# A change to a kernel

A Trainium2 kernel in Tile. Each change is traced through the code before it is run; then its result is given, and at the end why.

## The inputs

From the reference program:

~~~python
D_MODEL = 1024
BATCH = 1
SEQ = 512
DEPTH = 2
DEC_BATCH = 1
DEC_SEQ = 32
PAST_LEN = 128
CHUNK = 64
EXPAND = 2
MIX_WIDTH = EXPAND * D_MODEL
N_A_LAYERS = DEPTH // 2
N_B_LAYERS = DEPTH - N_A_LAYERS
RWKV_HEAD = 64
RWKV_HEADS = MIX_WIDTH // RWKV_HEAD
DECAY_RANK = 64
ICLR_RANK = 64
SB_HEAD = 128
SB_HEADS = MIX_WIDTH // SB_HEAD
BLOCK_Q = 128
RMS_EPS = 1e-6
GN_EPS = 64e-5
L2_EPS = 1e-12
kernel_name = "yoco_rwkv7_stickbreaking_stream"
_drawn_inputs = setup_inputs
def setup_inputs(seed: int = 0) -> dict:
    key = jax.random.key(seed)
    ks = iter(jax.random.split(key, 48))
    f32 = jnp.float32
    nrm = lambda shape, s: jax.random.normal(next(ks), shape, f32) * s
    uni = lambda shape: jax.random.uniform(next(ks), shape, f32)
    D, E, NA, NB = D_MODEL, MIX_WIDTH, N_A_LAYERS, N_B_LAYERS
    return {
        'x_prompt': nrm((BATCH, SEQ, D), 1.0),
        'x_sample': nrm((DEC_BATCH, DEC_SEQ, D), 1.0),
        'cache_k': nrm((DEC_BATCH, PAST_LEN, SB_HEADS, SB_HEAD), 1.0),
        'cache_v': nrm((DEC_BATCH, PAST_LEN, SB_HEADS, SB_HEAD), 1.0),
        'state_wkv': nrm((NA, DEC_BATCH, RWKV_HEADS, RWKV_HEAD, RWKV_HEAD), RWKV_HEAD ** -0.5),
        'state_shift': nrm((NA, DEC_BATCH, D), 1.0),
        'c_prompt': nrm((BATCH, D), 1.0),
        'c_sample': nrm((DEC_BATCH, D), 1.0),
        'a_norm_g': 1.0 + nrm((NA, D), 0.05),
        'a_ada_w': nrm((NA, D, 3 * D), 0.5 * D ** -0.5),
        'a_ada_b': nrm((NA, 3 * D), 0.01),
        'a_w_in': nrm((NA, D, 4 * E), D ** -0.5),
        'a_mu_in': uni((NA, 4, D)),
        'a_mu_w': uni((NA, D)),
        'a_mu_a': uni((NA, D)),
        'a_w0': nrm((NA, E), 0.5),
        'a_w1': nrm((NA, D, DECAY_RANK), D ** -0.5),
        'a_w2': nrm((NA, DECAY_RANK, E), 0.5 * DECAY_RANK ** -0.5),
        'a_a0': nrm((NA, E), 0.5),
        'a_a1': nrm((NA, D, ICLR_RANK), D ** -0.5),
        'a_a2': nrm((NA, ICLR_RANK, E), 0.5 * ICLR_RANK ** -0.5),
        'a_k_k': 0.85 + nrm((NA, E), 0.05),
        'a_k_a': 1.0 + nrm((NA, E), 0.05),
        'a_r_k': nrm((NA, RWKV_HEADS, RWKV_HEAD), 0.1),
        'a_ln_g': 1.0 + nrm((NA, E), 0.05),
        'a_ln_b': nrm((NA, E), 0.01),
        'a_w_out': nrm((NA, E, D), E ** -0.5),
        'kv_norm_g': 1.0 + nrm((D,), 0.05),
        'kv_w': nrm((D, 2 * E), D ** -0.5),
        'k_gain': 1.0 + nrm((SB_HEAD,), 0.05),
        'b_norm_g': 1.0 + nrm((NB, D), 0.05),
        'b_ada_w': nrm((NB, D, 3 * D), 0.5 * D ** -0.5),
        'b_ada_b': nrm((NB, 3 * D), 0.01),
        'b_w_in': nrm((NB, D, 2 * E), D ** -0.5),
        'b_q_gain': 1.0 + nrm((NB, SB_HEAD), 0.05),
        'b_w_out': nrm((NB, E, D), E ** -0.5),
    }
def setup_inputs(seed=0):
    import zlib
    import numpy as np
    out = dict(_drawn_inputs(seed))
    spreads = {}
    factors = {'cache_k': 2.906,
     'a_ada_b': 2.883,
     'a_mu_w': 3.06,
     'a_ln_g': 3.761,
     'a_ln_b': 8.0,
     'b_norm_g': 4.578,
     'b_ada_b': 8.0,
     'b_q_gain': 8.0}
    for name, (base, spread) in spreads.items():
        noise = np.random.default_rng([zlib.crc32(name.encode()), seed]).standard_normal(out[name].shape)
        drawn = base * np.exp(spread * noise) if base else spread * noise
        out[name] = __import__('jax').numpy.asarray(drawn.astype(out[name].dtype))
    for name, factor in factors.items():
        out[name] = (out[name] * factor).astype(out[name].dtype)
    return out
~~~

## The kernel

This version passes the check below. Parts that the changes do not touch are left out, as marked.

~~~python
from contextlib import ExitStack
import numpy as np
import concourse.bass as bass
import concourse.tile as tile
from concourse import mybir
from concourse.masks import make_identity
from concourse._compat import with_exitstack
F32 = mybir.dt.float32
F32R = mybir.dt.float32r
BF16 = mybir.dt.bfloat16
AF = mybir.ActivationFunctionType
ALU = mybir.AluOpType
PSUM = bass.MemoryType.PSUM
DRAM = bass.MemoryType.DRAM
P = 128
D = 1024
E = 2048
NK = D // P
NE = E // P
SEQ = 512
DEC = 32
T = SEQ + DEC
HT = T // 2
C = 64
NCH = 9
# ... lines 26 to 31 left out
SHIFT = {
# ... lines 33 to 55 left out
    "A plan_lm prod 5": 0.0204,
    "A plan_lm prod 6": -0.0095,
    "A plan_lm turn 0": 0.0066,
    "A plan_lm turn 1": 0.005,
    "A plan_lm turn 2": 0.0066,
    "A plan_lm turn 3": 0.0066,
    "A plan_lm turn 4": 0.0066,
    "A plan_lm turn 5": -0.0111,
    "A plan_lm turn 6": 0.0066,
    "A plan_lm turn 7": 0.0066,
    "A plan_lm turn 8": 0.0066,
# ... lines 67 to 69 left out
    "A plan_m turn 0": 0.0064,
    "A plan_m turn 1": -0.0071,
    "A plan_proj quantum": -0.0107,
    "A plan_v tcopy 0": -0.0014,
    "A plan_v tcopy 4": -0.0036,
    "A plan_v tcopy 8": -0.0014,
# ... lines 76 to 80 left out
def tile_encoder(ctx: ExitStack, tc: tile.TileContext, i, o):
    nc = tc.nc
    V, A, G, TE, SY = nc.vector, nc.scalar, nc.gpsimd, nc.tensor, nc.sync
    const = ctx.enter_context(tc.tile_pool(name="const", bufs=1))
# ... lines 85 to 88 left out
    def auxt():
        return aux.tile([P, 512], F32, tag="aux", name="aux")
# ... lines 91 to 95 left out
    ident = const.tile([P, P], F32, name="ident")
    make_identity(nc, ident)
    identb = const.tile([P, P], BF16, name="identb")
    V.tensor_copy(identb, ident)
    ones = const.tile([P, P], F32, name="ones")
    G.memset(ones, 1.0)
    blk = const.tile([P, P], F32, name="blk")
    G.memset(blk, 0.0)
    G.memset(blk[0:64, 0:64], 1.0)
    G.memset(blk[64:128, 64:128], 1.0)
    cen = const.tile([P, P], F32, name="cen")
    V.scalar_tensor_tensor(cen, blk, -1.0 / 64, ident, ALU.mult, ALU.add)
# ... lines 108 to 111 left out
    epsgn = const.tile([P, 1], F32, name="epsgn")
    G.memset(epsgn, GN_EPS)
    cmask = const.tile([P, 2, C], F32, name="cmask")
    G.memset(cmask, 1.0)
    for hb in range(2):
        r = slice(64 * hb, 64 * hb + 64)
        G.affine_select(out=cmask[r, 0, :], in_=cmask[r, 0, :], compare_op=ALU.is_gt, fill=0.0,
                        base=0, pattern=[[1, C]], channel_multiplier=-1)
        G.affine_select(out=cmask[r, 1, :], in_=cmask[r, 1, :], compare_op=ALU.is_ge, fill=0.0,
                        base=0, pattern=[[1, C]], channel_multiplier=-1)
# ... lines 122 to 145 left out
    def rows_turn(tag):
        names, t, rows = vrows[tag]
        ps = auxt()
        TE.transpose(ps[:, :rows], t[:rows, :], ident[:rows, :rows])
# ... lines 150 to 161 left out
    def ada_turn(ps, out, bias, row, n0, gn):
        A.copy(row[0:32 * gn], ps[0:32 * gn])
        pt = auxt()
        for q in range(4):
            TE.transpose(pt[:, q * P:q * P + 32 * gn], row[0:32 * gn, q * P:(q + 1) * P], ident[0:32 * gn, 0:32 * gn])
        V.tensor_tensor(out[:, n0:n0 + 4 * gn, :].rearrange("p (j q) s -> p j q s", q=4),
                        pt.rearrange("p (q j r) -> p j q r", q=4, r=32)[:, 0:gn, :, 0:2],
                        bias[:, n0:n0 + 4 * gn].rearrange("p (j q) -> p j q", q=4).unsqueeze(3)
# ... lines 170 to 189 left out
    def wsplit(raw):
# ... lines 191 to 195 left out
        A.copy(hi, raw)
        (V if onV[0] else G).tensor_tensor(out=lo, in0=raw, in1=hi.bitcast(F32), op=ALU.subtract)
# ... lines 198 to 206 left out
    def proj(xparts, consume, cnt):
# ... lines 208 to 211 left out
        for half in range(2):
            ps = mmp.tile([P, 512], F32, tag="mm", name="mm")
            s = slice(half * HT, (half + 1) * HT)
# ... lines 215 to 226 left out
    for n in range(NE):
        wsrc.append(cols(w_in, 0, n))
    wsrc += [cols(w_in, E, 0), cols(w_in, E, 1)]
    for n in range(NE):
        wsrc += [cols(w_in, 2 * E, n)] + ([cols(w_in, E, n + 2)] if n + 2 < NE else [])
    for n in range(NE):
# ... lines 233 to 235 left out
    for n in range(NE):
        wsrc += [cols(kv_w, 0, n), cols(kv_w, E, n)]
        if n == 0:
            for j in range(NE):
# ... lines 240 to 243 left out
    def split(src, hi, lo):
        A.copy(hi, src)
        V.tensor_tensor(out=lo, in0=src, in1=hi.bitcast(F32), op=ALU.subtract)
    xT_d = dram.tile([P, NK, T], F32, name="xT_d")
    mz_d = dram.tile([P, NK, T], F32, name="mz_d")
    rca_d = dram.tile([NE, P, 3, T], F32, name="rca_d")
    y_d = dram.tile([NE, P, T], F32, name="y_d")
    sz_d = dram.tile([NE, P, T], F32, name="sz_d")
    xm_d = dram.tile([NK, P, T], F32, name="xm_d")
    halves = [slice(0, HT), slice(HT, T)]
# ... lines 254 to 257 left out
    xtok.append((p1b.tile([DEC, D], F32, tag="lrm", name="xts"), DEC))
    for n, (t, rows) in enumerate(xtok):
# ... lines 260 to 288 left out
    for n, (t, rows) in enumerate(xtok):
        junk = p1a.tile([P, D], F32, tag="sgat", name="junk", bufs=2)
        A.activation(junk[:rows], t, AF.Square, accum_out=ss[:rows, n:n + 1])
    A.activation(ss, ss, AF.Ln, bias=epsrms, scale=1.0 / D)
    A.activation(ss, ss, AF.Exp, scale=-0.5)
    pss = chp.tile([P, 512], F32, tag="ch", name="pss")
    for k in range(NK):
        ps = auxt()
        for n in range(4):
            TE.transpose(ps[:, n * P:(n + 1) * P], xtok[n][0][:, k * P:(k + 1) * P], ident)
        V.tensor_copy(xT[:, k, 0:SEQ], ps)
        TE.transpose(pss[:, k * DEC:(k + 1) * DEC], xtok[4][0][:, k * P:(k + 1) * P], ident[:DEC, :DEC])
    A.copy(xT[:, :, SEQ:T], pss[:, :NK * DEC].rearrange("p (k t) -> p k t", t=DEC))
# ... lines 302 to 307 left out
    for n, (_, rows) in enumerate(xtok):
        V.tensor_scalar(out=diag[:rows, n, 0:rows], in0=ident[:rows, 0:rows], scalar1=ss[:rows, n:n + 1], scalar2=None,
                        op0=ALU.mult)
    ps, pss = auxt(), auxt()
    for n, (_, rows) in enumerate(xtok):
        TE.matmul(ps[:, n * P:(n + 1) * P] if n < 4 else pss[:, 0:DEC], ones[:rows], diag[:rows, n, 0:rows],
                  start=True, stop=True)
    A.copy(rstd[:, 0:SEQ], ps)
    A.copy(rstd[:, SEQ:T], pss[:, 0:DEC])
# ... lines 317 to 331 left out
    rows_load([(n, v8(i[s]), 16) for n, s in (("w0", "a_w0"), ("a0", "a_a0"), ("k_k", "a_k_k"), ("k_a", "a_k_a"),
                                              ("ln_g", "a_ln_g"), ("ln_b", "a_ln_b"))]
# ... lines 334 to 341 left out
    hs, dxs = h[:, :, SEQ:T], dx[:, :, SEQ:T]
    V.tensor_tensor(hs, hs, s1A[:, :, 1:2].broadcast_to([P, NK, DEC]), ALU.mult)
    V.tensor_tensor(hs, hs, adaA[:, 0:NK, 1:2].broadcast_to([P, NK, DEC]), ALU.add)
    stS = vecs["state_shift"].unsqueeze(2)
    V.tensor_tensor(out=dxs[:, :, 0:1], in0=stS, in1=hs[:, :, 0:1], op=ALU.subtract)
    V.tensor_tensor(out=dxs[:, :, 1:DEC], in0=hs[:, :, 0:DEC - 1], in1=hs[:, :, 1:DEC], op=ALU.subtract)
    def mixed(j, k, hi, lo):
        t = p1b.tile([P, T], F32, tag="mixt", name="mixt", bufs=3)
        V.scalar_tensor_tensor(t, dx[:, k, :], vecs["mu"][:, j * NK + k:j * NK + k + 1], h[:, k, :], ALU.mult, ALU.add)
        A.copy(hi[:, k, :], t)
        V.tensor_tensor(out=lo[:, k, :], in0=t, in1=hi[:, k, :].bitcast(F32), op=ALU.subtract)
    def hmod(k):
        A.activation(h[:, k, 0:SEQ], h[:, k, 0:SEQ], AF.Identity, scale=s1A[:, k, 0:1], bias=adaA[:, k, 0:1])
        A.activation(dx[:, k, 0:1], h[:, k, 0:1], AF.Copy, scale=-1.0)
    xr = [p1a.tile([P, NK, T], F32R, name="xr" + n) for n in "hl"]
    low = p1a.tile([P, T], F32, name="low")
    pl, pr = [auxt(), auxt()], [mmp.tile([P, 512], F32, tag="mm", name="mm") for _ in range(2)]
    def quantum_r0(k):
        wh, wl = wready[0][k // KH]
        for half in range(2):
            for n, (a, b) in enumerate(((wh, xr[0]), (wh, xr[1]), (wl, xr[0]))):
# ... lines 363 to 365 left out
    for k in range(NK):
        if k + 1 < NK:
            hmod(k + 1)
        V.tensor_tensor(out=dx[:, k, 1:SEQ], in0=h[:, k, 0:SEQ - 1], in1=h[:, k, 1:SEQ], op=ALU.subtract)
        mixed(0, k, *xr)
        for half in range(2):
            for n, (w, x) in enumerate([(lr, h), (lrm, dx)]):
# ... lines 373 to 377 left out
    G.memset(m01.rearrange("p (c t) -> p c t", t=C)[:, :, 0:1], 0.0)
# ... lines 379 to 382 left out
    for half in range(2):
# ... lines 384 to 388 left out
    ka1 = const.tile([P, NE], F32, name="ka1")
    V.tensor_scalar(out=ka1, in0=vecs["k_a"], scalar1=-1.0, scalar2=1.0, op0=ALU.mult, op1=ALU.add)
    qg = const.tile([P, 1], F32, name="qg")
    V.tensor_scalar(out=qg, in0=vecs["q_gain"], scalar1=float(P ** -0.5), scalar2=None, op0=ALU.mult)
    qinit = const.tile([108, 11, 32], F32, name="qinit")
    def identity_rows():
        idd = dram.tile([33, 32], F32, name="idd")
        SY.dma_start(idd, ident[0:33, 0:32])
# ... lines 397 to 400 left out
    def last_rows():
        hl = p1b.tile([P, 2, NK], F32, name="hl")
        V.tensor_copy(hl[:, 0, :], h[:, :, SEQ - 1])
        V.tensor_copy(hl[:, 1, :], h[:, :, T - 1])
        ps = auxt()
        TE.transpose(ps[:16, :P], hl.rearrange("p s k -> p (s k)"), ident)
# ... lines 407 to 424 left out
    class wk:
        @staticmethod
        def tile(shape, dt, tag, name, bufs=1, of=None):
            late = tag in ("vs", "vu", "mt", "blkr", "sw", "s0", "xs", "sgc", "st", "yr", "ysq")
            if of is not None:
                late = late or of % bufs != 0
                tag, bufs = f"{tag}{of % bufs}", 1
            return pools["B" if late else "A"].tile(shape, dt, tag=tag, name=name, bufs=bufs)
    def f9(ap):
        return ap.rearrange("p (c t) -> p c t", t=C)
    nd_d = dram.tile([NE, 36, 32, 32], F32, name="nd_d")
    qd_d = dram.tile([NE, 36, 33, 32], F32, name="qd_d")
# ... lines 437 to 440 left out
    def at(t, fn, *args):
        names = fn.__qualname__.split(".<locals>.")[1:]
        name = names[-1]
        alike = name in ("row", "add", "quantum", "x", "u", "s") or (name == "y" and args != (8,))
        key = " ".join([layer[0]] + names + [str(a) for a in args if not alike])
        agenda.append((t + SHIFT.get(key, 0.0), len(agenda), fn, args))
# ... lines 447 to 460 left out
    def plan_proj(x, idx, t0, t1, evac):
        ps = [None, None]
        def quantum(half, k):
# ... lines 464 to 467 left out
            s = slice(half * HT, (half + 1) * HT)
            for n, (a, b) in enumerate(((wh, xh), (wh, xl), (wl, xh))):
                TE.matmul(ps[half][:, :HT], a[:, k % KH, :], b[:, k, s], start=k + n == 0,
                          stop=k == NK - 1 and n == 2)
        def done(half):
            evac(half, ps[half][:, :HT], slice(half * HT, (half + 1) * HT))
        dt = (t1 - t0) / (2 * NK)
        for half in range(2):
# ... lines 476 to 478 left out
    def plan_a(q):
        p, t0 = q.p, q.p
        col = lambda n: vecs[n][:, p:p + 1]
        halves = [slice(0, HT), slice(HT, T)]
        def load():
            q.rca = wk.tile([P, 3, TP], F32, tag="rca", name="rca")
# ... lines 485 to 488 left out
        def alloc():
            q.ks = wk.tile([P, TP], F32, tag="ks", name="ks")
            G.memset(q.ks[:, T:TP], 0.0)
        at(t0 - 0.5, alloc)
        plan_proj(xk, q.kw, *q.kslot, lambda half, ps, s: A.copy(q.ks[:, s], ps))
        def decays():
            q.gx = wk.tile([P, NCH, C + 1], F32, tag="gx", name="gx")
            G.memset(q.gx[:, :, 0:1], 1.0)
            A.activation(q.gx[:, :, 1:C + 1], f9(q.sg), AF.Exp, scale=-KAPPA)
        at(t0 - 0.36, decays)
        def decays2():
            A.activation(q.sg, q.sg, AF.Exp, scale=KAPPA)
            q.gc = wk.tile([P, NCH], F32, tag="gc", name="gc", bufs=4)
            G.tensor_copy(q.gc[:, 0:NCH - 1], q.gx[:, 0:NCH - 1, C])
            G.tensor_copy(q.gc[:, NCH - 1:NCH], q.gx[:, NCH - 1, DEC:DEC + 1])
        at(t0 - 0.32, decays2)
        def rscaled():
            V.tensor_tensor(out=q.ar[:, :, 1, :], in0=f9(q.r), in1=q.gx[:, :, 1:C + 1], op=ALU.mult)
        at(t0 + 0.17, rscaled)
        def rate():
            q.k2 = wk.tile([P, TP], F32, tag="k2", name="k2")
            A.activation(q.k2, q.a, AF.Identity, scale=col("k_a"), bias=ka1[:, p:p + 1])
        at(t0 - 0.18, rate)
        def square(half):
            s = halves[half]
            if half == 0:
                q.sq = wk.tile([P, TP], F32, tag="sq", name="sq")
                G.memset(q.sq[:, T:TP], 0.0)
            A.activation(q.sq[:, s], q.ks[:, s], AF.Square, scale=col("k_k"))
        at(t0 - 0.21, square, 0)
        at(t0 + 0.017, square, 1)
        ps = [None, None]
        def norm(half):
            ps[half] = auxt()
            TE.matmul(ps[half][:, :HT], blk, q.sq[:, halves[half]], start=True, stop=True)
        def rsq(half):
            s = halves[half]
            A.activation(q.sq[:, s], ps[half][:, :HT], AF.Ln, bias=epsl2)
            A.activation(q.sq[:, s], q.sq[:, s], AF.Exp, scale=-0.5)
        def kkn(half):
            s = halves[half]
            V.scalar_tensor_tensor(q.sq[:, s], q.ks[:, s], col("k_k"), q.sq[:, s], ALU.mult, ALU.mult)
        for half in range(2):
# ... lines 532 to 537 left out
        def keys():
            q.kb = wk.tile([P, NCH, 3, C], F32, tag="kb", name="kb")
            V.tensor_tensor(out=q.kb[:, :, 1, :], in0=f9(q.k2), in1=f9(q.sg), op=ALU.mult)
        at(t0 + 0.075, keys)
        def kka():
            q.kka = q.ks
            V.tensor_tensor(out=q.kka, in0=q.sq, in1=q.a, op=ALU.mult)
        at(t0 + 0.125, kka)
        def kscaled():
            q.ar = wk.tile([P, NCH, 2, C], F32, tag="ar", name="ar", bufs=3, of=q.p)
            V.tensor_tensor(q.ar[:, :, 0, :], f9(q.sq), q.gx[:, :, 0:C], ALU.mult)
        at(t0 + 0.14, kscaled)
        def mb(hd):
            hs = slice(64 * hd, 64 * hd + 64)
            V.scalar_tensor_tensor(q.kb[hs, :, 2 - 2 * hd, :], f9(q.kka)[hs], -1.0, f9(q.sg)[hs], ALU.mult, ALU.mult)
        at(t0 + 0.19, mb, 0)
        at(t0 + 0.215, mb, 1)
        def bonus():
            q.rk = wk.tile([P, T], F32, tag="rk", name="rk", bufs=2, of=q.p)
            V.tensor_tensor(out=q.rk, in0=q.r[:, 0:T], in1=q.k2[:, 0:T], op=ALU.mult)
        at(t0 + 0.32, bonus)
    def plan_lm(q):
        t0 = q.p
        def kw(c, hd):
            return q.kb[64 * hd:64 * hd + 64, c, 1 - hd:3 - hd].rearrange("p a t -> p (a t)")
        pp = {}
        def prod(c):
            if c == 0:
                q.lm = wk.tile([P, 2, NCH, 2, C], F32, tag="lm", name="lm", bufs=3, of=q.p)
            for hd in range(2):
                if c % 4 == 0:
                    pp[hd] = auxt()
                rr = slice(64 * hd, 64 * hd + 64)
                TE.matmul(pp[hd][:, c % 4 * P:(c % 4 + 1) * P], kw(c, hd),
                          q.ar[rr, c].rearrange("p a t -> p (a t)"), start=True, stop=True)
        def mask(c0, n, hd):
# ... lines 574 to 601 stand in the diff
        def nblock(hd, b):
            r0 = 64 * (1 - hd) + 32 * b
            return q.lm[r0:r0 + 32, hd, :, 0, 32 * b:32 * b + 32]
        def store(hd, b):
            m = (2 * hd + b) * NCH
            SY.dma_start(nd[m:m + NCH].rearrange("c s t -> s c t"), nblock(hd, b))
        def fetch(hd, b):
            m = (2 * hd + b) * NCH
            SY.dma_start(nblock(hd, b), qd[m:m + NCH, 0:32].rearrange("c s t -> s c t"))
        for hd in range(2):
            for b in range(2):
                at(t0 + 0.62, store, hd, b)
                at(t0 + 1.73, fetch, hd, b)
        def load(g):
            if g == 0:
                q.npt = wk.tile([108, 32, 32], F32, tag="npt", name="npt")
            SY.dma_start(q.npt[36 * g:36 * g + 36], nd)
        def out(g):
            SY.dma_start(qd.rearrange("m (i g) t -> g m i t", g=3)[g], q.qp[36 * g:36 * g + 36])
        for g in range(3):
            at(t0 + 0.70, load, g)
            at(t0 + 1.635, out, g)
        def init():
            q.qp = wk.tile([108, 11, 32], F32, tag="qp", name="qp")
            G.tensor_copy(q.qp, qinit)
        at(t0 + 0.78, init)
        def row(j):
            ni, nt = j // 3 + 1, 31 - j
            tmp = wk.tile([108, 11, 32], F32, tag="qtmp", name="qtmp")
            q.tt = tmp[:, 0:ni, 0:nt]
            G.tensor_tensor(q.tt, q.npt[:, j, j + 1:32].unsqueeze(1).broadcast_to([108, ni, nt]),
                            q.qp[:, 0:ni, j:j + 1].broadcast_to([108, ni, nt]), ALU.mult)
        def add(j):
            ni = j // 3 + 1
            G.tensor_tensor(q.qp[:, 0:ni, j + 1:32], q.qp[:, 0:ni, j + 1:32], q.tt, ALU.add)
# ... lines 637 to 640 left out
    def plan_m(q):
        t0 = q.p
        r1 = lambda hd: slice(64 * (1 - hd), 64 * (1 - hd) + 32)
        r2 = lambda hd: slice(64 * (1 - hd) + 32, 64 * (1 - hd) + 64)
        ps = {}
        def turn(hd):
            if hd == 0:
                q.mt = wk.tile([P, NCH, 32], F32, tag="mt", name="mt")
            V.transpose(q.mt[r1(hd)], q.lm[r1(hd), hd, :, 0, 0:32])
        def left():
            ps[0] = auxt()
            for c in range(NCH):
# ... lines 653 to 655 left out
        def lcopy(hd):
            A.copy(q.mt[r2(hd)].rearrange("p c t -> p (c t)"), ps[0][r2(hd), :32 * NCH])
        def right():
            ps[1] = auxt()
            for c in range(NCH):
# ... lines 661 to 663 left out
        def rcopy(hd):
            A.copy(q.lm[r1(hd), hd, :, 0, 32:64], ps[1][r1(hd), :32 * NCH].rearrange("p (m t) -> p m t", t=32))
        for hd in range(2):
            at(t0 + 1.86 + 0.015 * hd, turn, hd)
# ... lines 668 to 671 left out
    def plan_v(q):
        p, t0 = q.p, q.p + 1
        def evac(half, ps, s):
            if half == 0:
                q.vs = wk.tile([P, C + TP], F32, tag="vs", name="vs", bufs=3, of=q.p)
                G.memset(q.vs[:, 0:C], 0.0)
                G.memset(q.vs[:, C + T:], 0.0)
                q.bv = q.vs[:, C:C + T]
            A.copy(q.bv[:, s], ps)
        plan_proj(xv, q.vw, t0, t0 + 0.5, evac)
        pw = {}
        def turn(w0):
            n = min(4, NCH + 1 - w0)
            if w0 == 0:
                q.vu = wk.tile([P, NCH, 2, C], F32, tag="vu", name="vu", bufs=2)
            ps = pw[w0] = auxt()
            for w in range(n):
                m = P if w0 + w < NCH else C
                TE.transpose(ps[0:m, w * P:(w + 1) * P], q.vs[:, (w0 + w) * C:(w0 + w) * C + m], ident)
        def tcopy(w0):
            n = min(4, NCH + 1 - w0)
            pv = pw[w0].rearrange("p (w h f) -> p w h f", h=2, f=C)
            e0 = max(w0, 1)
            A.copy(q.vu[0:64, e0 - 1:w0 + n - 1, 0, :], pv[0:64, e0 - w0:n, 0, :])
            o1 = min(w0 + n, NCH)
            A.copy(q.vu[64:128, w0:o1, 1, :], pv[64:128, 0:o1 - w0, 1, :])
        for w0 in range(0, NCH + 1, 4):
            at(t0 + 0.71 + 0.01 * w0, turn, w0)
            at(t0 + 0.732 + 0.01 * w0, tcopy, w0)
        pb = [None, None]
        def scaled():
            q.blkr = wk.tile([P, P], F32, tag="blkr", name="blkr")
            A.activation(q.blkr, blk, AF.Copy, scale=vecs["r_k"][:, p:p + 1])
        at(t0 + 0.6, scaled)
        def total(half):
            pb[half] = auxt()
            TE.matmul(pb[half][:, :HT], q.blkr, q.rk[:, half * HT:(half + 1) * HT], start=True, stop=True)
        def times(half):
            s = slice(half * HT, (half + 1) * HT)
            V.tensor_tensor(q.bv[:, s], pb[half][:, :HT], q.bv[:, s], ALU.mult)
        for half in range(2):
            at(t0 + 0.82 + 0.03 * half, total, half)
            at(t0 + 0.845 + 0.03 * half, times, half)
        def sload():
            q.sw = wk.tile([64, 2, 64], F32, tag="sw", name="sw")
            SY.dma_start(q.sw, i["state_wkv"][0, 0, 2 * p:2 * p + 2].rearrange("h v k -> v h k"))
        at(t0 + 0.5, sload)
        def sturn():
            pw["s"] = auxt()
            TE.transpose(pw["s"][:, 0:64], q.sw.rearrange("v h k -> v (h k)"), ident[0:64, 0:64])
# ... lines 722 to 728 stand in the diff
    def plan_c(q):
        p, t0 = q.p, q.p + 2
        state = {}
        ps = {}
        us = lambda hd: slice(64 * (1 - hd), 64 * (1 - hd) + 64)
        hs = lambda hd: slice(64 * hd, 64 * hd + 64)
        chank = lambda: chp.tile([P, 512], F32, tag="ch", name="ch")
        def lv(n):
            x = ps["x", n] = chank()
# ... lines 738 to 744 stand in the diff
            for hd in range(2):
                TE.matmul(ps["x", n][us(hd), j * 64:j * 64 + 64], q.ar[hs(hd), c, 0, :], state[c][hs(hd), :],
                          start=False, stop=True)
        def x(n):
            m = len(STEPS[n])
            if n == 0:
                state[8] = q.s0
                lv(0)
            else:
                as_(n, 0, n)
            q.xs = wk.tile([P, 2, C], F32, tag="xs", name="xs", bufs=2)
            V.tensor_copy(q.xs[:, 0:m].rearrange("p m t -> p (m t)"), ps["x", n][:, 0:64 * m])
            for c in STEPS[n]:
                if c in state:
                    sg = ps["g", c] = wk.tile([P, 64], F32, tag="sgc", name="sgc", bufs=2)
                    A.activation(sg, state[c], AF.Copy, scale=q.gc[:, c:c + 1])
        def u(n):
            pu = chank()
            m = len(STEPS[n])
            for j, c in enumerate(STEPS[n]):
                for hd in range(2):
                    TE.matmul(pu[us(hd), j * 64:j * 64 + 64], q.lm[us(hd), hd, c, 0, :], q.xs[us(hd), j, :],
                              start=True, stop=True)
# ... lines 768 to 773 stand in the diff
                for hd in range(2):
                    TE.matmul(psn[hs(hd), j * 64:j * 64 + 64], q.kbt[:, c, hs(hd)], q.vu[:, c, hd, :],
                              start=True, stop=True)
            for j, c in enumerate(STEPS[n]):
                new = wk.tile([P, 64], F32, tag="st", name="st", bufs=6)
                src, gc = psn[:, j * 64:j * 64 + 64], q.gc[:, c:c + 1]
                if c not in state:
                    V.tensor_scalar(out=new, in0=src, scalar1=gc, scalar2=None, op0=ALU.mult)
# ... lines 782 to 810 stand in the diff
        def sturn():
            ps["f"] = auxt()
            for n, c in enumerate((8, 9)):
                TE.transpose(ps["f"][0:64, n * P:(n + 1) * P], state[c], ident)
        def sout():
            so = wk.tile([P, HT], F32, tag="ysq", name="ysq")[0:64, 0:2 * P].rearrange("v (s f) -> v s f", s=2)
            A.copy(so.rearrange("v s f -> v (s f)"), ps["f"][0:64, 0:2 * P])
# ... lines 818 to 825 stand in the diff
        halves = [slice(0, HT), slice(HT, T)]
        ps = {}
        def center(half):
            ps["c", half] = auxt()
            TE.matmul(ps["c", half][:, :HT], cen, q.yr[:, halves[half]], start=True, stop=True)
        def square(half):
            q.ysq = wk.tile([P, HT], F32, tag="ysq", name="ysq")
            A.activation(q.ysq, ps["c", half][:, :HT], AF.Square)
        def var(half):
            ps["v", half] = auxt()
            TE.matmul(ps["v", half][:, :HT], blk, q.ysq, start=True, stop=True)
        def rsq(half):
            A.activation(q.ysq, ps["v", half][:, :HT], AF.Ln, bias=epsgn, scale=1.0 / 64)
            A.activation(q.ysq, q.ysq, AF.Exp, scale=-0.5)
        def out(half):
            yn = q.yr[:, halves[half]]
# ... lines 842 to 848 stand in the diff
            at(b + 0.067, rsq, half)
# ... lines 850 to 856 stand in the diff
        def load():
            wa = lowk[p // 4] = p1a.tile([P, 4 * P], F32, tag="wa", name="wa", bufs=2)
            SY.dma_start(wa[0:64], i["a_w2"][0][:, p * P:(p + 4) * P])
            SY.dma_start(wa[64:128], i["a_a2"][0][:, p * P:(p + 4) * P])
        def mm(half):
            if half == 0:
                st["t"] = p1a.tile([P, 2, T], F32, tag="sgat", name="sgat", bufs=2)
            s = halves[half]
            ps = [auxt(), auxt()]
            for n, (rows, _) in sources:
                TE.matmul(ps[n][:, :HT], lowk[p // 4][rows, p % 4 * P:(p % 4 + 1) * P], low[rows, s], start=True, stop=True)
            for n, (_, b) in sources:
                A.activation(st["t"][:, n, s], ps[n][:, :HT], AF.Sigmoid, bias=vecs[b][:, p:p + 1])
        def scan():
            V.tensor_tensor_scan(st["t"][:, 0, :], m01[:, 0:T], st["t"][:, 0, :], 0.0, ALU.mult, ALU.add)
        def store():
            SY.dma_start(rca_d[p, :, 1:3, :], st["t"])
        if p % 4 == 0:
            at(t - 0.15, load)
        at(t, mm, 0)
        at(t + 0.03, mm, 1)
        at(t + 0.05, scan)
        at(t + 0.09, store)
    lowk = {}
    def revac(p):
        st = {}
        def evac(half, ps, s):
            if half == 0:
                st["t"] = p1a.tile([P, T], F32, tag="rout", name="rout", bufs=2)
            A.copy(st["t"][:, s], ps)
        def store():
            SY.dma_start(rca_d[p, :, 0, :], st["t"])
        return evac, store
    xk, xv = [], []
# ... lines 891 to 901 left out
    for half in range(2):
# ... lines 903 to 906 left out
    pairs = [Pair() for _ in range(NE)]
    n = NE
    for p in range(2):
        pairs[p].kw = n
        n += 1
    for p in range(NE):
        pairs[p].p = p
        pairs[p].kslot = (p - 0.5, p)
        pairs[p].vw = n
        n += 1
        if p + 2 < NE:
            pairs[p + 2].kw = n
# ... lines 919 to 921 left out
    pairs[0].kslot = (-0.36, -0.1)
    ramp.append((pairs[0].kw, *pairs[0].kslot))
    ramp += [(p, -0.09 + 0.16 * (p - 11), -0.09 + 0.16 * (p - 10)) for p in range(11, 15)]
    pairs[1].kslot = (0.62, 0.9)
    ramp.append((pairs[1].kw, *pairs[1].kslot))
    ramp.append((15, 0.9, 1.0))
    ramp.append((pairs[0].vw, 1.0, 1.5))
    for n, (idx, a, b) in enumerate(ramp):
        if idx < NE:
            evac, store = revac(idx)
            plan_proj(xr, idx, a, b, evac)
            at(b + 0.05, store)
# ... lines 934 to 952 left out
    for p in range(NE):
# ... lines 954 to 959 left out
    for p, q in enumerate(pairs):
        if p >= 2:
            plan_load(q.kw, p - 0.95)
# ... lines 963 to 966 left out
    def plan_ada():
        st = {}
        def load(n, w, k0, nk, c0, cn):
            t = st[n] = pools["B"].tile([P, 2 * NCH * P], F32, tag=f"lm{1 + n % 2}", name="adaw", bufs=1)
            for k in range(nk):
                SY.dma_start(t[:, k * cn:(k + 1) * cn], w[(k0 + k) * P:(k0 + k + 1) * P, c0:c0 + cn])
        def mm(n, k0, nk, cn):
            if k0 == 0:
                st["ps"] = yp.tile([P, 512], F32, tag="y", name="pada")
                V.memset(st["ps"], 0.0)
            for k in range(nk):
                ada_mm(st["ps"], k0 + k, st[n][:, k * cn:(k + 1) * cn], cn // 512)
        def turn(out, bias, n0, gn):
            ada_turn(st["ps"], out, bias, pools["B"].tile([P, T], F32, tag="yr", name="adar")[:, 0:512], n0, gn)
        n = 0
        for w, out, bias, n0, gn in ((i["b_ada_w"][0], adaB, vecs["ada_bb"], 0, 4),
# ... lines 983 to 989 left out
            at(t + 0.02, turn, out, bias, n0, gn)
        st["end"] = t + 0.02
        return st["end"]
    T_ADA = plan_ada()
# ... lines 994 to 1011 left out
    def plan_z():
# ... lines 1013 to 1016 left out
        def mixed(k):
            t = xz[1][:, k, :].bitcast(F32)
            A.copy(xz[0][:, k, :], t)
# ... lines 1020 to 1024 left out
        def zplace(p):
            if p == 0 and not sz:
                if not z0:
                    z0.append(wk.tile([P, TP], F32, tag="k2", name="z0"))
# ... lines 1029 to 1041 left out
        def evac(p, half, ps, s):
            zp = zplace(p)[:, s]
            if p < 8:
                A.copy(zp, ps)
# ... lines 1046 to 1051 left out
        def ygate(p, step):
# ... lines 1053 to 1056 left out
            elif step == 1:
                A.activation(zp, zp, AF.Sigmoid)
            elif step == 2:
                V.tensor_tensor(t, t, zp, ALU.mult)
            elif step == 3:
                A.copy(hi, t)
# ... lines 1063 to 1071 left out
        for p in range(NE):
# ... lines 1073 to 1078 left out
            if p < 8:
                tg = T3 + 0.36 + 0.1 * p
            else:
                tg = max(T_ADA + 0.12 + 0.07 * (p - 8), slots[p][1] + 0.04)
            at(max(tg - 0.1, T_ADA + 0.04 if p >= 8 else 0), yload, p)
            for n, step in enumerate(range(5) if p < 8 else (0, 3, 4)):
                at(tg + 0.02 * n, ygate, p, step)
        wnext[0] = wnext[1] = base + NE
# ... lines 1087 to 1097 left out
    def residual(ps, half, s, xin, out, ada_t, k):
        if half == 0:
            V.scalar_tensor_tensor(out[:, s], ps, ada_t[:, 16 + k, 0:1], xin[:, s], ALU.mult, ALU.add)
        else:
            m = SEQ - HT
            V.scalar_tensor_tensor(out[:, HT:SEQ], ps[:, :m], ada_t[:, 16 + k, 0:1], xin[:, HT:SEQ], ALU.mult, ALU.add)
            V.scalar_tensor_tensor(out[:, SEQ:T], ps[:, m:], ada_t[:, 16 + k, 1:2], xin[:, SEQ:T], ALU.mult, ALU.add)
    xm = late.tile([P, NK, T], F32, name="xm")
    ssq = p3.tile([P, T], F32, name="ssq")
    for k in range(NK):
# ... lines 1108 to 1116 left out
        A.activation(xkv[0][:, k, :], xm[:, k, :], AF.Copy, scale=g)
        V.scalar_tensor_tensor(xkv[1][:, k, :], xm[:, k, :], g, xkv[0][:, k, :].bitcast(F32), ALU.mult, ALU.subtract)
        if k == 0:
            A.activation(ssq, xm[:, k, :], AF.Square)
        else:
            t = p3.tile([P, T], F32, tag="t3", name="sqt", bufs=4)
            A.activation(t, xm[:, k, :], AF.Square)
# ... lines 1124 to 1127 left out
    for half in range(2):
        s = slice(half * HT, (half + 1) * HT)
        ps = auxt()
        TE.matmul(ps[:, :HT], ones, ssq[:, s], start=True, stop=True)
        A.activation(rstd[:, s], ps[:, :HT], AF.Ln, bias=epsrms, scale=1.0 / D)
    A.activation(rstd, rstd, AF.Exp, scale=-0.5)
# ... lines 1134 to 1154 left out
    smask = p4.tile([P, DEC], BF16, name="smask")
    G.memset(smask, 0.0)
    G.affine_select(out=smask, in_=smask, compare_op=ALU.is_gt, fill=BIG, base=96, pattern=[[1, DEC]],
                    channel_multiplier=-1)
    G.affine_select(out=smask, in_=smask, compare_op=ALU.is_ge, fill=BIG, base=-96, pattern=[[0, DEC]],
# ... lines 1160 to 1164 left out
    oz = p4.tile([P, NE, T], F32, name="oz")
    halves = [slice(0, HT), slice(HT, T)]
    def turn5(x, pt):
        pt[0] = auxt()
        for n in range(4):
            TE.transpose(pt[0][:, n * P:(n + 1) * P], x[:, n * P:(n + 1) * P], ident)
    def turn1(x, pt):
        pt[1] = auxt()
        TE.transpose(pt[1][:, 0:P], x[:, T - P:T], ident)
# ... lines 1174 to 1178 left out
    def plan_zb(j, idx, t0, t1):
        st = {}
        def evac(half, ps, s):
            if half == 0:
                st["t"] = p4.tile([P, T], F32, tag="szb", name="szb", bufs=2)
            u = p4.tile([P, HT], F32, tag="nsq", name="sgm", bufs=2)
            A.activation(u, ps, AF.Sigmoid)
            V.tensor_tensor(st["t"][:, s], ps, u, ALU.mult)
        plan_load(idx, t0 - 0.2, 0.1)
        plan_proj(xb, idx, t0, t1, evac)
        def store():
            SY.dma_start(sz_d[j], st["t"])
        at(t1 + 0.05, store)
    def plan_k(q, t0, t1, ts):
# ... lines 1193 to 1197 left out
        plan_load(q.kw, t0 - 0.3, 0.1)
        plan_proj(xkv, q.kw, t0, t1, evac)
        pt = [None, None]
        def square(n):
# ... lines 1202 to 1204 left out
            A.activation(junk, tok(pt, n), AF.Square, accum_out=q.rk[:, n:n + 1])
        def rs():
            A.activation(q.rk, q.rk, AF.Ln, bias=epsrms, scale=1.0 / P)
            A.activation(q.rk, q.rk, AF.Exp, scale=-0.5)
# ... lines 1209 to 1222 left out
        def store():
            keep(q.kt, "k", j)
        at(ts + 0.16, store)
    def plan_v4(q, t0, t1, ts):
# ... lines 1227 to 1234 left out
        def out(n):
            if n == 0:
                q.v = p4.tile([P, 5, P], F32, tag="vt", name="vt", bufs=2)
                A.copy(q.v[:, 0:4].rearrange("p n f -> p (n f)"), pt[0])
            else:
                A.copy(q.v[:, 4], pt[1][:, 0:P])
# ... lines 1241 to 1248 left out
        def store():
            keep(q.v, "v", j)
        at(ts + 0.09, store)
    def plan_q(q, t0, t1):
# ... lines 1253 to 1262 left out
        def cturn():
            q.pc = auxt()
            TE.transpose(q.pc[:, 0:P], q.ck0, ident)
        def ccopy():
            q.ck = p4.tile([P, P], F32, tag="ckT", name="ckT", bufs=2)
            A.copy(q.ck, q.pc[:, 0:P])
        at(t0 + 0.2, cturn)
        at(t0 + 0.215, ccopy)
        def square(half, ps, s):
            px[half] = ps
            sq[half] = p4.tile([P, HT], F32, tag="nsq", name="nsq", bufs=2)
            A.activation(sq[half], ps, AF.Square)
        plan_load(q.qw, t0 - 0.3, 0.1)
        plan_proj(xb, q.qw, t0, t1, square)
        def norm(half):
            pn[half] = auxt()
            TE.matmul(pn[half][:, :HT], ones, sq[half], start=True, stop=True)
        def rs(half):
            A.activation(sq[half], pn[half][:, :HT], AF.Ln, bias=epsrms, scale=1.0 / P)
            A.activation(sq[half], sq[half], AF.Exp, scale=-0.5)
        def out(half):
            if half == 0:
                q.q = p4.tile([P, T], F32, tag="qT", name="qT", bufs=1)
                q.qc = p4.tile([P, DEC], F32, tag="qc", name="qc", bufs=1)
            else:
                m = SEQ - HT
                V.scalar_tensor_tensor(q.qc, px[1][:, m:HT], qg, sq[1][:, m:HT], ALU.mult, ALU.mult)
            V.scalar_tensor_tensor(q.q[:, halves[half]], px[half], qkg, sq[half], ALU.mult, ALU.mult)
        for half in range(2):
# ... lines 1292 to 1295 left out
    def plan_att(q):
        j, t0 = q.j, q.j
        blocks = {0: (0, 0, 0, SEQ, dmask, (1, 2, 3)), 1: (1, 0, P, SEQ, dmask, (2, 3)),
                  2: (2, 0, 2 * P, SEQ, dmask, (3,)), 3: (1, 384, 3 * P, SEQ, dmask, ()),
                  4: (2, 256, SEQ, T, None, (5,)), 5: (2, 288, SEQ, T, smask, ())}
        inbank = ((0,), (1, 3), (2, 4, 5))
        width = (512, 512, 320)
        bank, acc, z, sph, spl = ([None] * 3 for _ in range(5))
        att = lambda: atp.tile([P, 512], F32, tag="at", name="at")
        def logits(b):
            bank[b] = att()
            for n in inbank[b]:
                _, c0, u0, u1, mask, _ = blocks[n]
                keys = q.ck if n == 4 else q.k[:, T - P:T] if n == 5 else q.k[:, n * P:(n + 1) * P]
                TE.matmul(bank[b][:, c0:c0 + u1 - u0], keys, q.qc if n == 4 else q.q[:, u0:u1], start=True,
                          stop=mask is None)
                if mask is not None:
                    w = min(u1 - u0, P)
                    TE.matmul(bank[b][:, c0:c0 + w], identb, mask, start=False, stop=True)
        def scale(b):
            z[b] = p4.tile([P, 512], F32, tag=f"z{b}", name=f"z{b}", bufs=1)
            for n in inbank[b]:
                _, c0, u0, u1, _, _ = blocks[n]
                r = slice(c0, c0 + u1 - u0)
# ... lines 1320 to 1325 left out
        def soft(b, step):
# ... lines 1327 to 1330 left out
            elif step == 1:
                A.activation(x, x, AF.Exp, scale=-1.0)
            elif step == 2:
                A.activation(x, x, AF.Ln, bias=1.0)
            elif step == 3:
                V.scalar_tensor_tensor(x, z[b][:, :w], 0.0, x, ALU.max, ALU.add)
            elif step == 4:
                sph[b] = p4.tile([P, 512], F32R, tag=f"sph{b}", name=f"sph{b}", bufs=1)
                A.copy(sph[b][:, :w], x)
# ... lines 1340 to 1342 left out
        def tails(b):
# ... lines 1344 to 1346 left out
            for n in inbank[b]:
                _, c0, u0, u1, _, later = blocks[n]
                for x in parts(b):
                    todo.append((n, c0, c0 + u1 - u0, ntri, x[:, c0:c0 + u1 - u0]))
                for m in later:
                    bm, cm, v0, v1, _, _ = blocks[m]
                    for x in parts(bm):
                        todo.append((n, c0 + v0 - u0, c0 + u1 - u0, nones, x[:, cm:cm + v1 - v0]))
            for e, (n, a, c, w, x) in enumerate(todo):
# ... lines 1356 to 1359 left out
        def weigh(b):
            A.activation(z[b][:, :width[b]], z[b][:, :width[b]], AF.Exp)
        for n, b in enumerate((0, 1, 2)):
            at(t0 + 0.12 + 0.04 * n, logits, b)
            at(t0 + 0.155 + 0.045 * n, scale, b)
            for step in range(6):
                at(t0 + 0.185 + 0.07 * n + 0.03 * step, soft, b, step)
        for n, b in enumerate((2, 1, 0)):
# ... lines 1368 to 1371 left out
        def values(n):
            if n == 0:
                out["p"] = auxt()
            b, c0, u0, u1, _, _ = blocks[n]
# ... lines 1376 to 1389 left out
    def plan_xb():
        st = {}
        def norm(k):
            V.tensor_tensor(xm[:, k, :], xm[:, k, :], rstd, ALU.mult)
        def affine(k):
            t = st[k] = p4.tile([P, T], F32, tag="szb", name="xbt", bufs=2)
            for s, lo_, hi_ in ((0, 0, SEQ), (1, SEQ, T)):
                A.activation(t[:, lo_:hi_], xm[:, k, lo_:hi_], AF.Identity, scale=s1B[:, k, s:s + 1],
                             bias=adaB[:, k, s:s + 1])
# ... lines 1399 to 1415 left out
        q.kw, q.vw = n, n + 1
# ... lines 1417 to 1449 left out
        ps = auxt()
# ... lines 1451 to 1453 left out
        ps = auxt()
# ... lines 1455 to 1494 left out
~~~

## The check

Each version is built for the chip and then run in the instruction-level simulator with its race detector on. The run must end, and the outputs must be finite and agree with the reference within bounds. A version can fail by a data race, a semaphore race, a deadlock, NaN or inf, wrong values, a read of memory that it has not written, or a refusal by the build. The simulator fills memory that was never written with NaN and refuses most reads of bytes that still belong to an earlier tile. Tile gives a tile its slot at its first write; tiles of one tag take their slots in the order in which the code first writes them, while other ready work may be reordered; a deadlock over slots is found when the kernel is built. The race detector takes semaphore waits and drains, with what follows from them, as order. Queue order serves between TensorE's matmuls and transposes, except in the row-tile case below; on another engine it does not order a compute instruction's write after an earlier compute instruction's read, whatever the distance. It also counts as data races, when nothing orders them, two engines on one PSUM bank and 32-partition quadrant, reads included; two matmuls from different row tiles of one tiling mode into one bank and quadrant; and two Pool instructions in which different Q7 cores both read or both write the same 16 partitions, the cores being counted from each operand's start partition. A wait on an engine's compute instruction covers its earlier compute instructions. Most reads of SBUF or PSUM bytes last written under another tensor's name are refused, padding included.

## Change 1, to the kernel above

~~~diff
--- before.py
+++ after.py
@@ -574,28 +574,30 @@
             V.tensor_tensor(q.lm[:, hd, c0:c0 + n].rearrange("p c a t -> p c (a t)"),
                             pp[hd][:, :n * P].rearrange("p (m x) -> p m x", x=P),
                             cmask.rearrange("p a t -> p (a t)").unsqueeze(1).broadcast_to([P, n, P]), ALU.mult)
-        for c in range(NCH):
-            at(t0 + 0.29 + 0.03 * c + 0.02 * (c // 4), prod, c)
-        for g, (c0, n) in enumerate(((0, 4), (4, 4), (8, 1))):
-            tg = t0 + 0.29 + 0.03 * (c0 + n - 1) + 0.02 * g + 0.013
-            at(tg, mask, c0, n, 0)
-            at(tg + 0.02, mask, c0, n, 1)
-        def turn(c):
-            if c == 0:
-                q.kbt = wk.tile([P, NCH, P], F32, tag="kbt", name="kbt", bufs=3, of=q.p)
-            for hd in range(2):
-                if c % 8 == 0:
-                    pp["t", hd] = auxt()
-                hs = slice(64 * hd, 64 * hd + 64)
-                TE.transpose(pp["t", hd][:, c % 8 * C:(c % 8 + 1) * C], kw(c, hd), ident[hs, hs])
-        def tcopy(c0, n, hd):
-            A.copy(q.kbt[:, c0:c0 + n, 64 * hd:64 * hd + 64],
-                   pp["t", hd][:, :n * C].rearrange("p (c f) -> p c f", f=C))
-        for c in range(NCH):
-            at(t0 + 0.61 + 0.007 * c + 0.02 * (c // 8), turn, c)
+        def prods(c0, n):
+            for c in range(c0, c0 + n):
+                prod(c)
+        for (c0, n), tg in (((0, 4), 0.376), ((4, 4), 0.501), ((8, 1), 0.543)):
+            at(t0 + tg, prods, c0, n)
+            at(t0 + tg + 0.013, mask, c0, n, 0)
+            at(t0 + tg + 0.033, mask, c0, n, 1)
+        def turns():
+            q.kbt = wk.tile([P, NCH, P], F32, tag="kbt", name="kbt", bufs=3, of=q.p)
+            for n in range(3):
+                pp["t", n] = auxt()
+            for c in range(NCH):
+                for hd in range(2):
+                    hs = slice(64 * hd, 64 * hd + 64)
+                    to = pp["t", hd][:, c * C:(c + 1) * C] if c < 8 else pp["t", 2][:, hd * C:(hd + 1) * C]
+                    TE.transpose(to, kw(c, hd), ident[hs, hs])
+        def tcopy(hd):
+            A.copy(q.kbt[:, 0:8, 64 * hd:64 * hd + 64], pp["t", hd].rearrange("p (c f) -> p c f", f=C))
+        def tcopy8():
+            A.copy(q.kbt[:, 8], pp["t", 2][:, 0:P])
+        at(t0 + 0.626, turns)
         for hd in range(2):
-            at(t0 + 0.668, tcopy, 0, 8, hd)
-            at(t0 + 0.705, tcopy, 8, 1, hd)
+            at(t0 + 0.64 + 0.02 * hd, tcopy, hd)
+        at(t0 + 0.68, tcopy8)
     def plan_b(q):
         t0 = q.p
         nd, qd = nd_d[q.p], qd_d[q.p]
@@ -722,7 +724,7 @@
         def scopy():
             q.s0 = wk.tile([P, 64], F32, tag="s0", name="s0", bufs=2)
             A.copy(q.s0, pw["s"][:, 0:64])
-        at(t0 + 0.87, sturn)
+        at(t0 + 0.6265, sturn)
         at(t0 + 0.89, scopy)
     T0, TW = -1.98, 0.16
     STEPS = [(0, 8)] + [(c,) for c in range(1, 8)]
@@ -738,7 +740,7 @@
             for j, c in enumerate(STEPS[n]):
                 for hd in range(2):
                     TE.matmul(x[us(hd), j * 64:j * 64 + 64], q.lm[hs(hd), hd, c, 0, :], q.vu[hs(hd), c, hd, :],
-                              start=True, stop=state.get(c) is None)
+                              start=True, stop=c == 0)
                 if n == 0 and state.get(c) is not None:
                     as_(n, j, c)
         def as_(n, j, c):
@@ -768,6 +770,11 @@
             cs = slice(n, n + 1) if m == 1 else slice(0, 9, 8)
             V.tensor_copy(q.vu[64:128, cs, 0, :], pu[64:128, 0:64 * m].rearrange("p (m t) -> p m t", m=m))
             A.copy(q.vu[0:64, cs, 1, :], pu[0:64, 0:64 * m].rearrange("p (m t) -> p m t", m=m))
+            if n < 7:
+                lv(n + 1)
+            yrs(n)
+            if n == YS:
+                yrs(8)
         def s(n):
             psn = chank()
             for j, c in enumerate(STEPS[n]):
@@ -782,29 +789,35 @@
                 else:
                     V.scalar_tensor_tensor(new, src, gc, ps["g", c], ALU.mult, ALU.add)
                 state[9 if c == 8 else c + 1] = new
-            if n < 7:
-                lv(n + 1)
-        def y(c):
+            ymv(n)
+            if n == YS:
+                ymv(8)
+                q.yr = wk.tile([P, T], F32, tag="yr", name="yr")
+                A.copy(q.yr[:, SEQ:T], ps["y"][:, 0:DEC])
+        YS = 3
+        def yplace(c):
             n = DEC if c == 8 else C
             if c == 0:
                 q.yps = yp.tile([P, 512], F32, tag="y", name="y")
-            yo, off = (chank(), 0) if c == 8 else (q.yps, c * C)
-            if c in state:
-                for hd in range(2):
-                    TE.matmul(yo[hs(hd), off:off + n], state[c][hs(hd), :], q.ar[hs(hd), c, 1, 0:n],
-                              start=True, stop=False)
+            if c == 8 and "y" not in ps:
+                ps["y"] = auxt()
+            return (ps["y"], 0, n) if c == 8 else (q.yps, c * C, n)
+        def yrs(c):
+            if c == 0:
+                return
+            yo, off, n = yplace(c)
+            for hd in range(2):
+                TE.matmul(yo[hs(hd), off:off + n], state[c][hs(hd), :],
+                          q.ar[hs(hd), c, 1, 0:n], start=True, stop=False)
+        def ymv(c):
+            yo, off, n = yplace(c)
             for hd in range(2):
                 TE.matmul(yo[hs(hd), off:off + n], q.vu[:, c, hd, :], q.lm[:, hd, c, 1, 0:n],
-                          start=c not in state, stop=True)
-            if c == 8:
-                q.yr = wk.tile([P, T], F32, tag="yr", name="yr")
-                A.copy(q.yr[:, SEQ:T], yo[:, 0:n])
+                          start=c == 0, stop=True)
         for n in range(8):
             at(t0 + (3 * n) / 24, x, n)
             at(t0 + (3 * n + 1) / 24, u, n)
             at(t0 + (3 * n + 2) / 24, s, n)
-            at(t0 + (3 * n + 2) / 24 + 0.002, y, n)
-        at(t0 + 0.42, y, 8)
         def ycopy():
             A.copy(q.yr[:, 0:SEQ], q.yps)
         at(t0 + 1.005, ycopy)
@@ -818,8 +831,8 @@
             for n, name in enumerate(("wkv_prompt", "wkv_sample")):
                 SY.dma_start(o[name][0, 0, 2 * p:2 * p + 2].rearrange("h v k -> v h k"),
                              so[:, n].rearrange("v (h k) -> v h k", h=2))
-        at(t0 + 1.006, sturn)
-        at(t0 + 1.02, sout)
+        at(t0 + 1.0835, sturn)
+        at(t0 + 1.092, sout)
     def plan_d(q):
         p, t0 = q.p, q.p + 3
         col = lambda n: vecs[n][:, p:p + 1]
@@ -842,7 +855,7 @@
             V.scalar_tensor_tensor(yn, ps["c", half][:, :HT], col("ln_g"), q.ysq, ALU.mult, ALU.mult)
             V.scalar_tensor_tensor(yn, yn, col("ln_b"), q.bv[:, halves[half]], ALU.add, ALU.add)
         for half in range(2):
-            b = t0 + 0.09 + 0.09 * half
+            b = t0 + 0.15 + 0.09 * half
             at(b, center, half)
             at(b + 0.02, square, half)
             at(b + 0.045, var, half)
@@ -850,7 +863,7 @@
             at(b + 0.095, out, half)
         def store():
             SY.dma_start(y_d[p], q.yr)
-        at(t0 + 0.30, store)
+        at(t0 + 0.37, store)
     def plan_decay(p, t):
         st = {}
         sources = list(enumerate(((slice(0, 64), "w0"), (slice(64, 128), "a0"))))
~~~

### Trace

1. The diff in order.
 - plan_lm: `prods` batches the nine `prod` calls as 4, 4 and 1. `turns` emits all 18 transposes into three `aux` tiles, `pp["t", 0]`, `pp["t", 1]` and `pp["t", 2]`. `tcopy(hd)` and `tcopy8` write `q.kbt`.
 - plan_v: `sturn` moves from 0.87 to 0.6265, so its `aux` tile is held longer.
 - `lv`: the stop flag becomes `c == 0`.
 - `u` now calls `lv(n + 1)`, `yrs(n)` and, at n = 3, `yrs(8)`.
 - `s` calls `ymv(n)` and, at n = 3, `ymv(8)`, and writes the tail of `q.yr`. `y` is split into `yplace`, `yrs` and `ymv`, and the sample output moves from tag `ch` to `aux`.
 - The final state transpose, plan_d and its store move later.

2. `prods`. For (0,4), c = 0 allocates `q.lm` and both `pp[0]` and `pp[1]`; c = 1..3 fill columns up to 512. For (4,4), c = 4 allocates a new pair. For (8,1), c = 8 allocates a third. Could a `mask` read the wrong pair? The times are 0.376, 0.389 and 0.409, then 0.501, 0.514 and 0.534, then 0.543, so each pair is read by its masks before being rebound. Within a bank, `pp[hd]` receives only rows `64 * hd`, one row tile per bank.

3. `turns`, shapes. `kw(c, hd)` takes 64 partitions starting at `64 * hd`, with two adjacent C-wide blocks flattened to 128 columns. Its transpose is [128, 64]. For c = 0, hd = 0 it goes to `pp["t", 0]` columns 0:64; c = 7 goes to 448:512. For c = 8 the target is `pp["t", 2][:, hd * C:(hd + 1) * C]`, columns 0:64 then 64:128. Shapes and indices fit. `tcopy8` reads columns 0:128 into `q.kbt[:, 8]`, which matches the former layout of `64 * hd`.

4. `turns`, banks. In banks 0 and 1 every transpose has one input partition start, 0 or 64. Does the third bank keep that property? At c = 8 the inner loop emits `TE.transpose(to, kw(8, 0), ident[0:64, 0:64])`, reading SBUF partitions 0-63, and then `TE.transpose(to, kw(8, 1), ident[64:128, 64:128])`, reading partitions 64-127. The first occupies array rows 0-63, the second rows 64-127: the same 64-row mode, different row tiles. Both outputs cover all 128 partitions, hence all four quadrants, of the one bank of `pp["t", 2]`.

5. Does something separate those two writes? The columns are disjoint, but the Trainium skill's PSUM page says that TensorE writes from different row tiles into one bank and quadrant must not coincide and that software has to synchronise them; it measures a collision there. The tile framework leaves two TensorE instructions to queue order, which is explicitly insufficient across row tiles. The check says the same. The two are consecutive in the loop, with no read of the tile between them; the first reader is `tcopy8`, after both. No semaphore can therefore arise from an intervening copy. The removed code allocated `pp["t", hd] = auxt()` again at c = 8 for each `hd`, and that separation is gone. This is a data race, repeated for every pair.

6. Could three live `aux` tiles deadlock? The count of `aux` buffers stands in lines left out. Even with two, the third tile's first write could await `tcopy(0)`, which depends only on the transposes of bank 0, all already issued. No cycle follows from the printed lines.

7. plan_v `sturn`. `sload` at 0.5 writes `q.sw` before 0.6265. `scopy` needs only that bank and an `s0` slot; the tile from two pairs earlier was last read at steps n = 0 and, for `yrs(8)`, n = 3 of a chain already over. It closes.

8. `lv` flags. For n = 0, c = 0 starts and stops; c = 8 starts in columns 64:128 and `as_(0, 1, 8)` accumulates right after. The second start clears bits of the finished c = 0 columns, without touching data. For n = 4, `lv(4)` in `u(3)` starts the bank with stop False, and `x(4)` calls `as_(4, 0, 4)` with `stop=True`. For n = 7, `u(6)` does `lv(7)` and `x(7)` closes it; `u(7)` skips by `n < 7`. Both matmuls of a half use rows `hs(hd)` into `us(hd)`, one row tile per quadrant pair.

9. `ch` slots. The order is x0, pu0, x1, psn0, pu1, x2, psn1. At most x(n+1) and psn(n) must coexist, since pu(n) is released by its two copies. Two slots suffice; the count itself is left out.

10. `yrs` and `ymv`. n = 0: `yrs` returns, and `ymv(0)` allocates `q.yps` and starts. n = 3: `yrs(3)` reads `state[3]`, set in `s(2)`; `yrs(8)` reads `state[8]`, still `q.s0`, and `ymv(8)` finishes before `q.yr` is copied. n = 7: `state[7]` comes from `s(6)`. No other start enters `yps` between `yrs(n)` and `ymv(n)`. The row-64 state matmuls of each `hd` go to different quadrants, and the `ymv` matmuls have K = 128, another tiling mode. `YS` is bound before the agenda runs.

11. Late moves. `state[8]` is rebound by `s(7)` before the final `sturn` at 1.0835. Of six `st` slots, the next pair's first step adds two to two still live. `sout` at p+3.092 precedes plan_d's p+3.15; the store at p+3.37 precedes the next `q.yr` at about p+3.458. Left-out shifts may move these slightly, while tracked dependencies still order them.

12. Weighing. The scheduling, accumulation and state changes hold on the printed lines. The certain fault is the shared third bank in `turns`: two adjacent transposes from row tiles 0 and 64 into one bank and all quadrants, unordered on every schedule. The values would likely be right otherwise, so the race detector is forecast to report a data race.

Verdict before the run: it fails with a data race (chance of passing: 5 in 100).

### Result

The version failed with a data race.

~~~text
PsumBankConflict: PSUM bank conflict (core 0): PE WRITE(aux_1959) and the earlier PE WRITE(aux_1959) both use PSUM bank 2, partitions 0-31, and nothing orders them: the earlier instruction is PE instruction #998 and engine PE is only synchronized with PE instructions through #978. PSUM collision: two Tensor Engine matmuls from different row tiles (stationary operands at SBUF partitions 0 and 64, tiling mode 64x128) write the same PSUM bank quadrant (partitions 0-127 and 0-127) without ordering. The PE array runs different row tiles of one tiling mode concurrently; on trn2 this is NRT error 1004 (PSUM_COLLISION) at 4 or more fp32 columns per matmul and silently wrong sums at 1-2 columns.
Prior Instruction I-1976 :  PE Matmult wait:S[DVE_49]>=172 out=[dt.float32@aux_1959_set:[[512, 128], [1, 64]]] in=[dt.float32@ident_69_set:[[128, 64], [1, 64]], dt.float32@kb_1659_set+1600:[[1728, 64], [1, 128]]] start_tensor_calc=True stop_tensor_calc=True is_transpose=True tile_size=(64, 128) tile_position=(0, 0) 
Current Instruction I-1977 :  PE Matmult out=[dt.float32@aux_1959_set+64:[[512, 128], [1, 64]]] in=[dt.float32@ident_69_set+8256:[[128, 64], [1, 64]], dt.float32@kb_1659_set+112128:[[1728, 64], [1, 128]]] start_tensor_calc=True stop_tensor_calc=True is_transpose=True tile_size=(64, 128) tile_position=(64, 0)  update:S[PE_49]+=2
~~~

## Trying a fix

Steps 4 and 5 found this fault: aux_1959 is `pp["t", 2]`, and I-1976 and I-1977 are its transposes for `hd` 0 and 1, at tile positions (0, 0) and (64, 0). A repair must give each `hd` its own bank at c = 8.

~~~diff
--- before.py
+++ after.py
@@ -584,18 +584,24 @@
         def turns():
             q.kbt = wk.tile([P, NCH, P], F32, tag="kbt", name="kbt", bufs=3, of=q.p)
-            for n in range(3):
+            for n in range(2):
                 pp["t", n] = auxt()
-            for c in range(NCH):
+            for c in range(NCH - 1):
                 for hd in range(2):
                     hs = slice(64 * hd, 64 * hd + 64)
-                    to = pp["t", hd][:, c * C:(c + 1) * C] if c < 8 else pp["t", 2][:, hd * C:(hd + 1) * C]
-                    TE.transpose(to, kw(c, hd), ident[hs, hs])
+                    TE.transpose(pp["t", hd][:, c * C:(c + 1) * C], kw(c, hd), ident[hs, hs])
+        def turns8():
+            for hd in range(2):
+                hs = slice(64 * hd, 64 * hd + 64)
+                pp["t8", hd] = auxt()
+                TE.transpose(pp["t8", hd][:, 0:C], kw(8, hd), ident[hs, hs])
         def tcopy(hd):
             A.copy(q.kbt[:, 0:8, 64 * hd:64 * hd + 64], pp["t", hd].rearrange("p (c f) -> p c f", f=C))
         def tcopy8():
-            A.copy(q.kbt[:, 8], pp["t", 2][:, 0:P])
+            for hd in range(2):
+                A.copy(q.kbt[:, 8, 64 * hd:64 * hd + 64], pp["t8", hd][:, 0:C])
         at(t0 + 0.626, turns)
         for hd in range(2):
             at(t0 + 0.64 + 0.02 * hd, tcopy, hd)
+        at(t0 + 0.67, turns8)
         at(t0 + 0.68, tcopy8)
     def plan_b(q):
~~~

Each of the four transpose tiles now receives one row tile only, and live tiles never share a bank. `turns8` comes after both `tcopy` calls, so at most two of these tiles plus the early `sturn` tile are live in code order, fewer than before. The `aux` count and the left-out shifts remain unseen. The rewritten flags in `lv`, `yrs` and `ymv` have not been reached by the run and could hide a second fault, though they read as sound. Chance of passing: 83 in 100.

The patched version passed the check.

The run confirms that one bank for each `hd` at c = 8 cures the fault; the patched version was not run on a chip. Separate banks are not the only repair, although the text before the patch says that a repair must give each `hd` its own: a semaphore wait that orders the two transposes would also meet the rule. It gives up part of the batching: `turns8` stands apart from `turns`, with a fourth tile and a second copy in `tcopy8`. The printed code shows no other such place. The left-out `aux` count, named in the forecast, sufficed for the build.

## Why change 1 failed

The rule is on the Trainium skill's PSUM page: TensorE writes from different row tiles of one tiling mode into one bank and quadrant must be ordered by software, even at disjoint columns. Before the change, the fresh `auxt()` for each `hd` at c = 8 kept the two apart. A chip would be harmed too: the page measures error 1004 at four or more fp32 columns, and these write 64.

The trace in hindsight. Steps 4 and 5 decided it, and they hold. The times of step 11 hold: `at(t0 + 1.092, sout)` with t0 = p + 2 gives p + 3.092, and `s(3)` at t0 + 11/24 gives about p + 3.458 for pair p + 1, where t0 is p + 3. Steps 6 and 9 lean on pool sizes in left-out lines, but a deadlock over slots is found when the kernel is built, and the failing version was built and ran as far as the race. Its run did not settle the accumulation and values that steps 8, 10 and 11 argue; the patched version keeps those lines and passed, so its outputs agree with the reference within bounds.

To carry over. When a change packs small transposes or matmuls into one PSUM tile, check the start partition of each one's operands: two row tiles of one tiling mode must not write the same bank and quadrant, even in disjoint columns, without a wait or a drain that orders them.
